# A change to a kernel

A Trainium2 kernel in raw Bass. Each change is traced through the code before it is run; then its result is given, and at the end why.

## The inputs

From the reference program:

~~~python
D_MODEL = 1024
BATCH = 1
SEQ = 256
DEPTH = 2
HEAD_DIM = 64
N_HEADS = D_MODEL // HEAD_DIM
N_MIXERS = 4
GROUP_HEADS = N_HEADS // N_MIXERS
GROUP_WIDTH = GROUP_HEADS * HEAD_DIM
D_FF = 4 * D_MODEL
NORM_EPS = 1e-6
Q_BLOCK = 128
NEG_INF = -1e30
FORCE = 1e30
TINY = 1e-30
N_BUCKETS = 32
MAX_DISTANCE = 128
N_BIAS_HEADS = 3 * GROUP_HEADS
MOBA_BLOCK = 256
MOBA_TOPK = 3
MOBA_Q_CHUNK = 64
NSA_KV_DIM = HEAD_DIM
CMP_LEN = 32
CMP_STRIDE = 16
CMP_HIDDEN = 256
SLC_LEN = 64
SLC_TOPN = 4
WINDOW = 512
DIFF_HALF = HEAD_DIM // 2
SPLIT_SIZES = ((GROUP_WIDTH,) * 3
               + (GROUP_WIDTH,) * 3
               + (GROUP_WIDTH,)
               + (NSA_KV_DIM,) * 6
               + (3 * GROUP_HEADS,)
               + (GROUP_WIDTH,) * 3)
D_IN = sum(SPLIT_SIZES)
GRID_W = 64
CTX_LEN = 256
N_MIXERS_2 = 3
CHUNK = 64
EPS = 1e-6
ALPHA = (2 * DEPTH) ** 0.25
BETA = (8 * DEPTH) ** -0.25
M_INNER = 2 * D_MODEL
M_HEADS = 4
M_DV = M_INNER // M_HEADS
M_DQK = M_DV // 2
def setup_inputs(seed=0):
    out = dict(first_inputs(seed))
    for name, value in second_inputs(seed + 1).items():
        if name != "x":
            out[name + "_2"] = value
    return out
def setup_inputs(seed=0):
    import zlib
    import numpy as np
    out = dict(_drawn_inputs(seed))
    spreads = {}
    factors = {'cmp_pos_k': 8.0,
     'cmp_pos_v': 3.117,
     'diff_lambda': 3.555,
     'ada_b_2': 5.054,
     'ffn_conv_b_2': 8.0,
     'm_conv_b_2': 8.0,
     'm_w_gates_2': 3.162,
     'm_norm_g_2': 8.0,
     'a_w_dq_2': 8.0,
     'a_q_norm_2': 8.0,
     'a_w_uq_2': 8.0,
     'a_w_dkv_2': 3.552,
     'a_kv_norm_2': 8.0,
     'a_w_out_2': 3.721}
    for name, (base, spread) in spreads.items():
        noise = np.random.default_rng([zlib.crc32(name.encode()), seed]).standard_normal(out[name].shape)
        drawn = base * np.exp(spread * noise) if base else spread * noise
        out[name] = jnp.asarray(drawn.astype(out[name].dtype))
    for name, factor in factors.items():
        out[name] = (out[name] * factor).astype(out[name].dtype)
    return out
~~~

## The kernel

This version passes the check below. Parts that the changes do not touch are left out, as marked.

~~~python
import math
from contextlib import ExitStack
import numpy as np
import concourse.bass as bass
from concourse import mybir
P = 128
F32 = mybir.dt.float32
ALU = mybir.AluOpType
ACT = mybir.ActivationFunctionType
AX = mybir.AxisListType.X
D = 1024
KD = D // P
T = 256
T2 = 2 * T
LAT = T
# ... lines 16 to 20 left out
SLOT = 2048
R = 2
# ... lines 23 to 28 stand in the diff
SIDE_W = CMP_W + ADA_W
ALPHA = (2 * DEPTH) ** 0.25
# ... lines 31 to 40 left out
        self.at, self.n = {}, 0
    def add(self, name, count=1):
        self.at[name] = self.n
        self.n += count
    def __call__(self, name, i=0):
        return self.at[name] + i
def units():
# ... lines 48 to 51 left out
    for h in range(4):
        out.append(dict(kind="mb", h=h, q=4 + h // 2, k=6 + h // 2, r=64 * (h % 2), kk=64, v=("vn", 1), bias=h,
                        first=True, last=True, chunk=2 + h // 2, row=64 * (h % 2)))
    for h in range(4):
        for b, kind in enumerate(("cmp", "slc", "win")):
            out.append(dict(kind=kind, h=h, q=8 + h // 2, k=13 + b, r=64 * (h % 2), kk=64, v=(kind, 0), bias=4 + h,
                            first=b == 0, last=b == 2, chunk=4 + h // 2, row=64 * (h % 2), gate=4 * b + h))
    for h in range(4):
        for c in range(2):
            out.append(dict(kind="df", h=h, q=10 + h // 2, k=12 + h // 2, r=64 * (h % 2) + 32 * c, kk=32, v=("vn", 2),
                            bias=8 + h, first=c == 0, last=c == 1, chunk=6 + h // 2, row=64 * (h % 2), c=c))
# ... lines 63 to 66 left out
def params1_layout():
    p = Plan()
    for l in range(DEPTH):
# ... lines 70 to 73 left out
        p.add(("dlam", l), 128)
    p.add("table", 12)
    p.add("strict", 384)
    p.add("cmask", 32)
    p.add("halves", 128)
# ... lines 79 to 84 stand in the diff
        p.add(("subln", l), 1)
        for s in range(2):
            p.add(("ln_g", l, s), KD)
            p.add(("ln_b", l, s), KD)
# ... lines 89 to 95 stand in the diff
    p.add("m_norm", 16)
    p.add("q_norm", 3)
    p.add("kv_norm", 2)
    return p
def consts_layout():
    p = Plan()
    p.add("ident", 128)
    p.add("ones", 128)
    p.add("rope", 256)
# ... lines 105 to 107 left out
    p.add("sums", 2)
    return p
# ... lines 110 to 115 stand in the diff
        self.name, self.tickets, self.K, self.T, self.src, self.natural = name, tickets, K, T_, src, natural
        across = tickets // (T_ // P) * 4 if natural else tickets
# ... lines 118 to 146 left out
def stream_plan():
# ... lines 148 to 176 left out
        w.group(("ffn_in", 1, i), 8 if i < 5 else 4, KD, T, "h", fresh=None if i else 7)
    w.group(("ffn_out", 1), 8, NFF, T, "ffa")
# ... lines 179 to 188 stand in the diff
        n.add(("hid", l))
        n.add(("hidT", l))
        for i in range(NU + 3):
            if i == CMP_AT:
                n.add(("kc", l))
                n.add(("vc", l))
            if i < NU:
# ... lines 196 to 201 stand in the diff
                n.add(("O", l, i - 3))
            elif 0 <= i - 3 < NU:
                n.at[("O", l, i - 3)] = n.at[("O", l, i - 4)]
# ... lines 205 to 209 left out
        n.add(("down", l), 8)
# ... lines 211 to 263 left out
ST = stream_plan()
N = ticket_plan()
# ... lines 266 to 272 left out
    def __call__(self, sem, more=1):
        self.n[id(sem)] = self.n.get(id(sem), 0) + more
        return self.n[id(sem)]
def build(nc, tokens, stream, side, params, params1, consts, onehot, out, scratch):
    with ExitStack() as ctx:
        def sb(name, shape):
            return ctx.enter_context(nc.sbuf_tensor(name, shape, F32))
        def sem(name):
            return ctx.enter_context(nc.semaphore(name))
        bank = [ctx.enter_context(nc.psum_tensor(f"bank{i}", [P, 512], F32)) for i in range(BANKS)]
        ring = sb("ring", [P, R, SLOT])
        ws = ctx.enter_context(nc.sbuf_tensor("ws", [P, 2, 2, SLOT], FR))
        xs = ctx.enter_context(nc.sbuf_tensor("xs", [P, 2, 4 * T], FR))
        slot_full = [sem(f"slot_full{i}") for i in range(R)]
        side_full = [sem(f"side_full{i}") for i in range(SIDE)]
        w_high = sem("weights_high_ready")
        slot_done = sem("slot_done")
# ... lines 290 to 292 left out
        bank_full = [sem(f"bank_full{i}") for i in range(BANKS)]
        bank_free = [sem(f"bank_free{i}") for i in range(BANKS)]
        xT = sb("xT", [P, KD, T2])
        hT = sb("hT", [P, KD, T2])
        par = sb("par", [P, PAR.n])
        con = sb("con", [P, CON.n])
# ... lines 299 to 303 left out
        def region(off, shape):
            n = int(np.prod(shape))
            ap = arena[:, off:off + n]
            if len(shape) == 2:
                ap = ap.rearrange("p (a b) -> p a b", a=shape[0])
            if len(shape) == 3:
                ap = ap.rearrange("p (a b c) -> p a b c", a=shape[0], b=shape[1])
            return ap
        def par_at(name, i=0, n=1):
            return par[:, PAR(name, i):PAR(name, i) + n]
        def con_at(name, n):
            return con[:, CON(name):CON(name) + n]
        ident = con_at("ident", 128)
        ones = con_at("ones", 128)
        o = Plan()
# ... lines 319 to 325 stand in the diff
        x3 = region(o("x3"), (2, 16, 16))
# ... lines 327 to 331 left out
        bias = region(o("bias"), (12, 384))
# ... lines 333 to 336 left out
        lamp = region(o("lamp"), (64,))
# ... lines 338 to 340 left out
        tbuf = region(o("t"), (4, 384))
# ... lines 342 to 348 stand in the diff
        relu = region(o("relu"), (2, 512))
        par1 = region(o("par1"), (PAR1.n,))
        assert o.n <= A1, o.n
        def par1_at(name, i=0, n=1):
            return par1[:, PAR1(name, i):PAR1(name, i) + n]
        halves = par1_at("halves", 0, 128)
# ... lines 355 to 416 left out
        amax_ready = sem("max_ready")
# ... lines 418 to 423 stand in the diff
        cbias_ready = sem("compressed_bias_ready")
# ... lines 425 to 447 left out
        lam_sum = sem("lambda_sums_ready")
        lam_exp = sem("lambda_exp_ready")
        out_copied = sem("out_copied")
        def ps(n, lo=0, hi=512):
            return bank[n % BANKS][:, lo:hi]
# ... lines 453 to 468 left out
            return s_ + 1 < len(ST.split) and ST.split[s_ + 1][0] == ST.split[s_][0] + 1
# ... lines 470 to 506 stand in the diff
                for j in range(CMP_W):
                    for i in range(2):
                        load(first + 2 * j + i)
                    load_side(l, j)
                at = ST.w[("out", l)] + R
                for w in range(first + 2 * CMP_W, at):
                    load(w)
# ... lines 514 to 516 left out
            for c in range(2):
                f = slice(c * T2, c * T2 + T2)
                sp.wait_ge(out_copied, c + 1)
                sp.dma_start(out.rearrange("b (a p) d -> p (b a) d", p=P)[:, :, f], osb[:, :, f]).then_inc(dma_out, 16)
            sp.wait_ge(dma_out, 32)
        @block.tensor
        def _(pe):
            seen = Count()
            mm = nc.tensor.matmul
# ... lines 526 to 531 left out
            def linear(g, first=0, end=None):
                N0 = N(g.name)
                for k in range(first, g.K if end is None else end):
                    w, j, q = g.w0 + k // g.kc, k % g.kc, g.q0 + k
                    if j == 0:
                        pe.wait_ge(slot_done, w + 1)
# ... lines 538 to 541 left out
                    for p in range(g.tickets):
# ... lines 543 to 546 left out
                        for i, (wi, xi) in enumerate(((0, 0), (0, 1), (1, 0))):
                            first, last = k == i == 0, k == g.K - 1 and i == 2
# ... lines 549 to 559 left out
            def summed_tail(g, i, lo):
# ... lines 561 to 578 left out
                pe.wait_ge(slot_done, w + 1)
# ... lines 580 to 606 left out
            def keep_warm(n, at, cols, count):
                if n >= BANKS:
                    pe.wait_ge(bank_free[n % BANKS], n // BANKS)
                for _ in range(count):
                    mm(ps(n, at, at + cols), ones, con[:, 0:cols], start=True, stop=True)
            def sum_squares(n, src, chunks, cols, stationary, by_chunk=False):
# ... lines 613 to 616 left out
                for k in range(chunks):
                    if by_chunk:
# ... lines 619 to 646 stand in the diff
                if n >= BANKS:
                    pe.wait_ge(bank_free[n % BANKS], n // BANKS)
                for j in range(16):
                    for i in range(4):
                        ins = mm(bank[n % BANKS][32 * i:32 * i + 16, 0:P], x3[:, i // 2, j, :], wd[i][:, j, :],
# ... lines 652 to 663 left out
                for i in range(NU + 3):
# ... lines 665 to 696 left out
                    if i <= ADA_W:
# ... lines 698 to 704 left out
                        if i < ADA_W:
                            for k in range(KD):
                                c = 32 * (k % 4)
                                ins = mm(bank[n % BANKS][c:c + 32, 0:T], cs[:, k, :], wd[:, k, :],
                                         start=(k < 4), stop=(k >= 4))
                        if i:
                            if i <= 2:
                                keep_warm(n, 384, 128, 6)
                            pe.wait_ge(mod_rows, seen(mod_rows))
# ... lines 714 to 719 stand in the diff
                        u, n = UNITS[j], N(("PT", l, j))
                        pe.wait_ge(sb_ready if u["kind"] == "sb" else p_ready, seen(sb_ready if u["kind"] == "sb" else p_ready))
# ... lines 722 to 724 left out
                        if u["kind"] == "cmp":
                            for t in range(2):
                                ins = nc.tensor.transpose(bank[n % BANKS][0:16, t * P:(t + 1) * P],
                                                          s[:, 16 * t:16 * t + 16], ident)
# ... lines 729 to 757 left out
                mm(ps(n), halves, relu[:, 0, :], start=True, stop=True).then_inc(bank_full[n % BANKS], 1)
# ... lines 759 to 770 left out
            pe.wait_ge(slot_full[(W("m_gates")) % R], 16 * ((W("m_gates")) // R + 1))
# ... lines 772 to 790 left out
            for h in range(MH):
                for z in range(2):
# ... lines 793 to 796 left out
                    mm(ps(n), ident[f, r:r + 1].to_broadcast([32, P]), rows[f, 0, :], start=True, stop=True).then_inc(bank_full[n % BANKS], 1)
                linear(G("m_qk", h), 0, 4)
                if h:
# ... lines 800 to 803 left out
                    mm(ps(n), ones, mqk[:, 0, :], start=True, stop=True).then_inc(bank_full[n % BANKS], 1)
# ... lines 805 to 827 left out
                for z in range(2):
# ... lines 829 to 832 left out
                    mm(ps(n), ident[f, r:r + 1].to_broadcast([32, P]), rows[f, 2, :], start=True, stop=True).then_inc(bank_full[n % BANKS], 1)
# ... lines 834 to 869 left out
            for i in range(2 * AH + 4):
                if i < 2 * AH:
# ... lines 872 to 879 left out
                    mm(ps(n), qr[0:64, h, t * P:(t + 1) * P], krope[0:64, :], start=False, stop=True).then_inc(bank_full[n % BANKS], 1)
# ... lines 881 to 916 left out
        def _(act_):
# ... lines 918 to 920 left out
            def exp_ln_tables():
# ... lines 922 to 928 stand in the diff
                    i = fed["w"]
                    w = ST.split[i][0]
                    act_.wait_ge(slot_full[w % R], 16 * (w // R + 1))
                    if i >= 2:
                        act_.wait_ge(*chunk_end(ST.split[i - 2][1]))
                    for half in range(2):
                        c = slice(half * SLOT // 2, (half + 1) * SLOT // 2)
                        do(ws[:, i % 2, 0, c], ring[:, w % R, c], ACT.Copy).then_inc(w_high, 1)
                    fed["w"] += 1
            def feed_to(q_):
                while fed["q"] <= q_:
                    q = fed["q"]
                    g, k, _, _, before = ST.chunks[q]
                    s_ = g.s0 + k // g.kc
                    weights_to(s_)
                    if g.src == "ffa":
                        act_.wait_ge(ffa_ready, NFF * g.name[1] + k + 1)
                    elif g.fresh is not None:
                        act_.wait_ge(h_ready, KD * g.fresh + k + 1)
                    if before is not None:
                        act_.wait_ge(*chunk_end(before))
                    do(split_x(q, 0), source(g, k), ACT.Copy).then_inc(x_high, 1)
                    fed["q"] += 1
                    if (k % g.kc == 1 or k == g.K - 1) and follows(s_):
                        weights_to(s_ + 1)
            def feed(g, more=0):
                feed_to(g.q0 + g.K - 1 + more)
            def squares(dst, src):
# ... lines 957 to 982 stand in the diff
                    feed(g, 1)
                    for p in range(g.tickets):
# ... lines 985 to 987 left out
                        if piece < 14:
                            do(qk[:, piece, :], ps(n, 0, T), ACT.Copy).then_inc(bank_free[n % BANKS], 1)
# ... lines 990 to 1002 left out
                for t in range(2):
                    n = N(("nat", l), 2 * t)
                    act_.wait_ge(bank_full[n % BANKS], n // BANKS + 1)
                    do(vn[:, 0:2, t, :], ps(n).rearrange("p (a b) -> p a b", a=2), ACT.Copy).then_inc(bank_free[n % BANKS], 1)
                    n += 1
                    act_.wait_ge(bank_full[n % BANKS], n // BANKS + 1)
                    do(vn[:, 2, t, :], ps(n, 0, T), ACT.Copy)
                    do(vsw[:, t, :], ps(n, T, T + 140), ACT.Copy).then_inc(bank_free[n % BANKS], 1)
                act_.wait_ge(bank_free[N(("nat", l), 1) % BANKS], N(("nat", l), 1) // BANKS + 1)
# ... lines 1012 to 1017 stand in the diff
                    if i == CMP_AT:
                        n = N(("kc", l))
                        act_.wait_ge(bank_full[n % BANKS], n // BANKS + 1)
                        do(kcT, ps(n, 0, 16), ACT.Copy).then_inc(bank_free[n % BANKS], 1)
                        n = N(("vc", l))
                        act_.wait_ge(bank_full[n % BANKS], n // BANKS + 1)
                        do(vc[0:16, :], bank[n % BANKS][0:16, 0:64], ACT.Copy).then_inc(bank_free[n % BANKS], 1)
                    if i < NU:
                        u, s, t = UNITS[i], sbuf[:, i % 3, :], tbuf[:, i % 2, :]
                        act_.wait_ge(logits_ready, seen(logits_ready))
                        if u["kind"] == "sb":
                            do(t, s, ACT.Abs).then_inc(act_own, 1)
                            act_.wait_ge(act_own, own(act_own))
                            do(t, t, ACT.Exp, scale=-1.0).then_inc(act_own, 1)
                            act_.wait_ge(act_own, own(act_own))
                            do(t, t, ACT.Ln, bias=one[:, :]).then_inc(exp_ready, 1)
                        elif u["kind"] == "cmp":
                            do(s[:, 0:16], s[:, 0:16], ACT.Exp, bias=st[:, i, 0:1])
                            do(s[:, 16:32], s[:, 16:32], ACT.Exp, bias=st[:, i, 1:2]).then_inc(exp_ready, 1)
                        else:
                            do(s[:, 0:128], s[:, 0:128], ACT.Exp, bias=st[:, i, 0:1], accum_out=st[:, i, 2:3])
                            do(s[:, 128:384], s[:, 128:384], ACT.Exp, bias=st[:, i, 1:2],
                               accum_out=st[:, i, 3:4]).then_inc(exp_ready, 1)
                    if i < ADA_W:
                        n = N(("ada", l, i))
                        act_.wait_ge(bank_full[n % BANKS], n // BANKS + 1)
                        do(arow[:, i % 2, :], ps(n, 0, T), ACT.Copy).then_inc(mod_rows, 1)
                    if 0 <= i - 1 < NU and UNITS[i - 1]["kind"] == "sb":
# ... lines 1046 to 1051 stand in the diff
                        act_.wait_ge(bank_full[n % BANKS], n // BANKS + 1)
                        if UNITS[j]["kind"] == "cmp":
                            do(ptb[0:16, j % 2, 0:256], bank[n % BANKS][0:16, 0:256], ACT.Copy).then_inc(bank_free[n % BANKS], 1)
                        else:
                            do(ptb[:, j % 2, :], ps(n, 0, 384), ACT.Copy).then_inc(bank_free[n % BANKS], 1)
                    if 0 <= i - 3 < NU and UNITS[i - 3]["last"]:
# ... lines 1058 to 1060 left out
                        do(mixed[half, u["chunk"], :], bank[n % BANKS][half, 0:T], ACT.Copy).then_inc(bank_free[n % BANKS], 1)
# ... lines 1062 to 1069 left out
                for i in range(4):
                    g = G("up", l, i)
                    feed(g, int(i < 3))
                    for p in range(8):
# ... lines 1074 to 1077 left out
                        do(relu[:, (p % 4) // 2, (p % 2) * T:(p % 2 + 1) * T], ps(n, 0, T), ACT.Relu).then_inc(bank_free[n % BANKS], 1)
# ... lines 1079 to 1082 left out
            def scale_residual(fresh, lo, half):
# ... lines 1084 to 1090 left out
                do(x, x, ACT.Copy, scale=ALPHA).then_inc(scaled_ready, 1)
            def centre_tap(dst, n, cols, w, b):
                return do(dst, ps(n, 0, cols), ACT.Identity, scale=w[:, 1:2], bias=b)
            for i in range(5):
                if i < 4:
                    nxt = G("m_up", i)
                for k in range(KD):
                    if i < 4:
                        feed_to(nxt.q0 + k)
                    if i and 1 <= k < 3:
                        for p in range(2 * k - 2, 2 * k):
# ... lines 1102 to 1107 left out
                            do(xm[:, j, :], ps(n), ACT.Copy).then_inc(bank_free[n % BANKS], 1)
# ... lines 1109 to 1118 left out
            do(grow[64:128, 1, :], grow[64:128, 1, :], ACT.Exp, scale=-1.0).then_inc(act_own, 1)
            act_.wait_ge(act_own, own(act_own))
            do(grow[64:128, 1, :], grow[64:128, 1, :], ACT.Ln, bias=one[64:128, :]).then_inc(lng_ready, 1)
            feed_to(G("m_v", 0).q0 + 9)
            act_.wait_ge(rows_ready, seen(rows_ready))
            do(rows[0:64, 1, :], rows[0:64, 1, :], ACT.Exp, scale=-1.0).then_inc(floor_ready, 1)
            for h in range(MH):
                feed(G("m_v", h), 2)
                for t in range(4):
                    n = N(("m_v", h), t)
                    act_.wait_ge(bank_full[n % BANKS], n // BANKS + 1)
                    do(mv[:, t, h * T2:(h + 1) * T2], ps(n), ACT.Copy).then_inc(bank_free[n % BANKS], 1)
                if h == 0:
                    n = N("m_aT")
                    act_.wait_ge(bank_full[n % BANKS], n // BANKS + 1)
                    do(aT.rearrange("p a b -> p (a b)"), ps(n, 0, 256), ACT.Copy).then_inc(bank_free[n % BANKS], 1)
            for h in range(MH):
# ... lines 1136 to 1146 left out
                for j in range(4):
                    n = N(("m_qk", h), j)
                    act_.wait_ge(bank_full[n % BANKS], n // BANKS + 1)
                    (do(mqk[:, j, :], ps(n), ACT.Copy, scale=1.0 if j < 2 else 1.0 / 16)).then_inc(bank_free[n % BANKS], 1)
# ... lines 1151 to 1162 left out
            def layer_norm(i, lo, name, g=None):
# ... lines 1164 to 1178 left out
                for k in range(KD):
# ... lines 1180 to 1184 left out
                    for seg in range(lo // T, 2):
                        t = slice(seg * T, seg * T + T)
                        ins = do(hT[:, k, t], xT[:, k, t], ACT.Identity, scale=fold[:, 1 - seg, k:k + 1],
                                 bias=fold[:, 3 - seg, k:k + 1])
# ... lines 1189 to 1234 left out
            for j in range(3):
                n = N("a_dq", j)
                act_.wait_ge(bank_full[n % BANKS], n // BANKS + 1)
                do(cq[:, j, :], ps(n, 0, T), ACT.Copy).then_inc(bank_free[n % BANKS], 1)
# ... lines 1239 to 1244 left out
            for h in range(AH):
                n = N("a_ukv", h)
                act_.wait_ge(bank_full[n % BANKS], n // BANKS + 1)
                do(kn[:, h, :], ps(n), ACT.Copy).then_inc(bank_free[n % BANKS], 1)
            act_.wait_ge(ckn_ready, 2)
            feed(G("a_v"), 1)
            for t in range(4):
                for c in range(2):
                    n = N("a_v", 2 * t + c)
                    act_.wait_ge(bank_full[n % BANKS], n // BANKS + 1)
                    do(av[:, t, c * T2:(c + 1) * T2], ps(n), ACT.Copy).then_inc(bank_free[n % BANKS], 1)
# ... lines 1256 to 1258 left out
            for h in range(AH):
                n = N(("a_uq", 0), h)
                act_.wait_ge(bank_full[n % BANKS], n // BANKS + 1)
                do(qn[:, h, :], ps(n, 0, T), ACT.Copy).then_inc(bank_free[n % BANKS], 1)
            feed(G("a_uq", 1))
            for i in range(2 * AH + 4):
# ... lines 1265 to 1269 left out
                if 0 <= i - 2 < 2 * AH:
# ... lines 1271 to 1273 left out
                    do(apt[:, (j // 2) % 2, :, (j % 2) * P:(j % 2 + 1) * P], ps(n).rearrange("p (a b) -> p a b", a=4),
                               ACT.Copy).then_inc(bank_free[n % BANKS], 1)
                if i >= 4 and i % 2 == 0 and (i - 4) // 2 < AH:
# ... lines 1277 to 1279 left out
                    do(aoT[:, h, :], ps(n, 0, T), ACT.Copy).then_inc(bank_free[n % BANKS], 1)
# ... lines 1281 to 1299 left out
        def _(dve):
# ... lines 1301 to 1305 left out
            def weights_to(s_):
                while fed["w"] <= s_:
                    i = fed["w"]
                    w = ST.split[i][0]
                    for half in range(2):
                        c = slice(half * SLOT // 2, (half + 1) * SLOT // 2)
                        dve.wait_ge(w_high, 2 * i + half + 1)
                        ins = v.tensor_tensor(ws[:, i % 2, 1, c], ring[:, w % R, c], ws[:, i % 2, 0, c].bitcast(F32), ALU.subtract)
                    ins.then_inc(slot_done, 1)
                    fed["w"] += 1
            def feed_to(q_):
                while fed["q"] <= q_:
                    q = fed["q"]
                    g, k, _, _, before = ST.chunks[q]
                    s_ = g.s0 + k // g.kc
                    weights_to(s_)
                    if g.src == "ffa":
                        dve.wait_ge(ffa_ready, NFF * g.name[1] + k + 1)
                    elif g.fresh is not None:
                        dve.wait_ge(h_ready, KD * g.fresh + k + 1)
                    dve.wait_ge(x_high, q + 1)
                    v.tensor_tensor(split_x(q, 1), source(g, k), split_x(q, 0).bitcast(F32),
                                    ALU.subtract).then_inc(x_done, 1)
                    fed["q"] += 1
                    if (k % g.kc == 1 or k == g.K - 1) and follows(s_):
                        weights_to(s_ + 1)
            def feed(g, more=0):
                feed_to(g.q0 + g.K - 1 + more)
            def normed(gain, g):
                dve.wait_ge(rstd_ready, seen(rstd_ready))
                for k in range(KD + 1):
                    if k < KD:
                        stt(hT[:, k, LAT:], xT[:, k, LAT:], par_at(gain, k), stat[:, 0, 0:T], ALU.mult, ALU.mult
                            ).then_inc(h_ready, 1)
                    if k:
                        feed_to(g.q0 + k - 1)
            v.memset(eps[:, :], EPS).then_inc(small_ready, 1)
            v.memset(one[:, :], 1.0).then_inc(small_ready, 1)
# ... lines 1344 to 1358 stand in the diff
                    v.tensor_scalar(hid[:, 0, :], hid[:, 0, :], 1.0, None, ALU.add).then_inc(dve_own, 1)
                    dve.wait_ge(dve_own, own(dve_own))
                    v.reciprocal(hid[:, 0, :], hid[:, 0, :]).then_inc(dve_own, 1)
# ... lines 1362 to 1374 stand in the diff
                    for b in range(12):
                        feed_to(first + b // 2)
                        v.tensor_copy(bias[:, b, 0:128], hankel[:, b, 0:128][:, ::-1])
                        v.tensor_copy(bias[:, b, 128:384], hankel[:, b, ::-1])
# ... lines 1379 to 1381 left out
                for i in range(2):
# ... lines 1383 to 1394 stand in the diff
                for i in range(4):
                    ins = v.tensor_copy(hrow[:, i, :], bank[n % BANKS][32 * i:32 * i + 16, 0:P])
# ... lines 1397 to 1401 left out
                gx = lamp.rearrange("p (a b) -> p a b", a=4)
# ... lines 1403 to 1405 left out
                dve.wait_ge(dve_own, own(dve_own))
# ... lines 1407 to 1412 stand in the diff
                v.reciprocal(lam[:, 16:40], lam[:, 16:40]).then_inc(dve_own, 1)
                dve.wait_ge(dve_own, own(dve_own))
                gates = lam[:, 16:40].rearrange("p (a b) -> p a b", a=2)
                dve.wait_ge(cbias_ready, 1)
                for i in range(NU + 1):
# ... lines 1418 to 1426 left out
                    if 1 <= i <= ADA_W + 1:
# ... lines 1428 to 1433 left out
                        else:
                            c = 4 * (i - 2)
                            v.tensor_tensor(mod[:, l, c:c + 4], ps(n, T, T + 4), par1_at(("ada_b", l), c, 4), ALU.add).then_inc(bank_free[n % BANKS], 1)
                    if i < NU:
# ... lines 1438 to 1440 left out
                        if u["kind"] == "sb":
                            stt(s, ps(n, 0, 384), scale, par1_at("strict", 0, 384), ALU.mult, ALU.add).then_inc(bank_free[n % BANKS], 1)
# ... lines 1443 to 1449 left out
                        else:
                            stt(s, ps(n, 0, 384), scale, bias[:, u["bias"], :], ALU.mult, ALU.add).then_inc(bank_free[n % BANKS], 1)
# ... lines 1452 to 1455 left out
                    if i >= 1:
# ... lines 1457 to 1459 left out
                        if u["kind"] == "sb":
# ... lines 1461 to 1466 left out
                            v.tensor_tensor(s, s, t, ALU.subtract).then_inc(arg_ready, 1)
                            continue
                        w = 128
                        if u["kind"] == "cmp":
                            w = 16
                            v.tensor_tensor(s[:, 0:32], s[:, 0:32], par1_at("cmask", 0, 32), ALU.mult).then_inc(dve_own, 1)
# ... lines 1473 to 1483 left out
                        if u.get("c"):
                            v.tensor_scalar(st[:, j, 4:6], st[:, j, 4:6], lam[:, 5:6], None, ALU.mult).then_inc(dve_own, 1)
                            dve.wait_ge(dve_own, own(dve_own))
                        end = 32 if u["kind"] == "cmp" else 384
                        v.tensor_scalar(s[:, 0:w], s[:, 0:w], st[:, j, 4:5], None, ALU.mult)
                        v.tensor_scalar(s[:, w:end], s[:, w:end], st[:, j, 5:6], None, ALU.mult).then_inc(p_ready, 1)
# ... lines 1490 to 1499 left out
                stt(m, m, lam[:, 6:7], stat[:, 0, :].rearrange("p (a b) -> p a b", a=2), ALU.mult, ALU.mult).then_inc(dfn_ready, 1)
                dve.wait_ge(dfn_ready, own(dfn_ready))
                feed(G("out", l))
                def residual(name):
                    for g in range(KD):
                        n = N((name, l), g)
                        dve.wait_ge(bank_full[n % BANKS], n // BANKS + 1)
                        v.tensor_tensor(xT[:, g, LAT:], xT[:, g, LAT:], ps(n, 0, T), ALU.add).then_inc(bank_free[n % BANKS], 1)
# ... lines 1508 to 1675 left out
            def folded(i, l, s_, mod_by):
                g, b = par_at(("ln_g", l, s_), 0, KD), par_at(("ln_b", l, s_), 0, KD)
                if mod_by:
                    for seg in range(2):
                        at = 2 * KD * mod_by[1] + 1 - seg
# ... lines 1681 to 1755 left out
            rope = con_at("rope", 256)
# ... lines 1757 to 1802 left out
def pack_constants():
# ... lines 1804 to 1832 left out
    onehot = (np.arange(33)[:, None] == bucket[None, :]).astype(np.float32)
# ... lines 1834 to 1863 left out
        put(("subln", l), np.tile(x["diff_subln"][l], 2)[:, None])
# ... lines 1865 to 1950 left out
def kernel(**inputs):
# ... lines 1952 to 1954 left out
    consts, onehot, strict, cmask = pack_constants()
    stream, side = pack_stream(inputs)
# ... lines 1957 to 1971 left out
~~~

## The check

Each version is built for the chip and then run in the instruction-level simulator with its race detector on. The run must end, and the outputs must be finite and agree with the reference within bounds. A version can fail by a data race, a semaphore race, a deadlock, NaN or inf, wrong values, a read of memory that it has not written, or a refusal by the build. The simulator fills memory that was never written with NaN and refuses most reads of bytes that still belong to an earlier tile. The race detector takes semaphore waits and drains, with what follows from them, as order. Queue order serves between TensorE's matmuls and transposes, except in the row-tile case below; on another engine it does not order a compute instruction's write after an earlier compute instruction's read, whatever the distance. It also counts as data races, when nothing orders them, two engines on one PSUM bank and 32-partition quadrant, reads included; two matmuls from different row tiles of one tiling mode into one bank and quadrant; and two Pool instructions in which different Q7 cores both read or both write the same 16 partitions, the cores being counted from each operand's start partition. A wait on an engine's compute instruction covers its earlier compute instructions. Most reads of SBUF or PSUM bytes last written under another tensor's name are refused, padding included.

## Change 1, to the kernel above

~~~diff
--- before.py
+++ after.py
@@ -23,6 +23,7 @@
 BANKS = 8
 SIDE = 4
 CMP_AT = 4
+CTX_AT = (25, 26, 27, 28)
 SQ_HEADS = DEPTH * (2 * KD + 1) + KD
 CMP_W = 4
 ADA_W = 24
@@ -79,6 +80,7 @@
     return p
 def params_layout():
     p = Plan()
+    p.add("cond", 16)
     for l in range(DEPTH):
         p.add(("g_attn", l), KD)
         p.add(("g_mlp", l), KD)
@@ -89,7 +91,6 @@
         p.add(("fconv_w", l), 3 * NFF)
         p.add(("fconv_b", l), NFF)
     p.add("g_final", KD)
-    p.add("cond", 16)
     p.add("mconv_w", 48)
     p.add("mconv_b", 16)
     p.add("b_gates", 1)
@@ -110,6 +111,8 @@
 PAR = params_layout()
 PAR1 = params1_layout()
 CON = consts_layout()
+CON_HEAD = CON("rope")
+PAR_HEAD = PAR(("ln_g", 0, 0))
 class Group:
     def __init__(self, name, tickets, K, T_, src, natural=False, fresh=None):
         self.fresh = fresh
@@ -179,10 +182,11 @@
     return w
 def ticket_plan():
     n = Plan()
-    n.add("bias")
     n.add("xT", KD)
     for l in range(DEPTH):
         n.add(("rms1", l))
+        if l == 0:
+            n.add("bias")
         for i in range(2):
             n.add(("proj", l, i), 8)
         n.add(("nat", l), 4)
@@ -196,6 +200,8 @@
                 n.add(("S", l, i))
             if i <= ADA_W:
                 n.add(("ada", l, i))
+            if l == 0 and i in CTX_AT:
+                n.add(("xC", i - CTX_AT[0]))
             if 0 <= i - 2 < NU:
                 n.add(("PT", l, i - 2))
             if 0 <= i - 3 < NU and UNITS[i - 3]["first"]:
@@ -319,7 +325,7 @@
         for name, n in (("qk", 16 * T), ("x2", 2 * T), ("x3", 512), ("vn", 6 * T), ("vsw", 280), ("mixed", KD * T),
                         ("act", 32 * T), ("bias", 12 * 384), ("cbias", 128), ("hid", 64), ("hrow", 4 * 128), ("hidg", 64), ("lamp", 64), ("kc", 32), ("vc", 64),
                         ("s", 3 * 384), ("t", 4 * 384), ("pt", 2 * 384), ("st", 8 * NU), ("lam", 64),
-                        ("relu", 2 * 512), ("par1", PAR1.n)):
+                        ("relu", 2 * 512), ("par1", PAR1.n), ("xctx", 2 * D)):
             o.add(name, n)
         qk = region(o("qk"), (16, T))
         x2 = region(o("x2"), (2, T))
@@ -342,7 +348,9 @@
         ptb = region(o("pt"), (2, 384))
         st = region(o("st"), (NU, 8))
         lam = region(o("lam"), (64,))
-        xnat = region(o("act") + 4096, (4, D))
+        xnat = hT.rearrange("p a b -> p (a b)")[:, 0:2 * D].rearrange("p (a b) -> p a b", a=2)
+        xctx = region(o("xctx"), (2, D))
+        oh = qk.rearrange("p a b -> p (a b)")[0:33, 0:512]
         hankel = region(o("s"), (12, T))
         side_slots = region(o("act"), (SIDE, SLOT))
         tz = region(o("mixed"), (4 * 353,)).rearrange("p (a b) -> p a b", a=4)
@@ -418,6 +426,7 @@
         aexp_ready = sem("attention_exp_ready")
         ap_ready = sem("attention_weights_ready")
         dma_x, dma_con, dma_par, dma_oh = sem("dma_x"), sem("dma_con"), sem("dma_par"), sem("dma_onehot")
+        dma_ctx, dma_ident, dma_head, dma_par1 = sem("dma_context"), sem("dma_ident"), sem("dma_head"), sem("dma_par1")
         dma_bv, dma_bias, dma_out = sem("dma_bias_vector"), sem("dma_bias"), sem("dma_out")
         dve_own, act_own = sem("dve_own"), sem("act_own")
         small_ready = sem("small_constants_ready")
@@ -470,37 +479,42 @@
         block = ctx.enter_context(nc.Block())
         @block.sync
         def _(sp):
-            sp.dma_start(con[:, :], consts).then_inc(dma_con, 16)
-            sp.dma_start(par[:, :], params).then_inc(dma_par, 16)
-            sp.dma_start(par1, params1).then_inc(dma_par, 16)
-            sp.dma_start(act.rearrange("p a b -> p (a b)")[0:33, 0:512], onehot).then_inc(dma_oh, 16)
-            sp.dma_start(xnat, tokens.rearrange("(a p) d -> p a d", p=P)).then_inc(dma_x, 16)
-            for i in range(R):
+            rows_of = tokens.rearrange("(a p) d -> p a d", p=P)
+            sp.dma_start(con[:, 0:CON_HEAD], consts[:, 0:CON_HEAD]).then_inc(dma_ident, 16)
+            sp.dma_start(xnat, rows_of[:, 2:4, :]).then_inc(dma_x, 16)
+            sp.dma_start(ring[:, 0, :], stream[0]).then_inc(slot_full[0], 16)
+            sp.dma_start(par[:, 0:PAR_HEAD], params[:, 0:PAR_HEAD]).then_inc(dma_head, 16)
+            sp.dma_start(oh, onehot).then_inc(dma_oh, 16)
+            sp.dma_start(par1, params1).then_inc(dma_par1, 16)
+            for i in range(1, R):
                 sp.dma_start(ring[:, i, :], stream[i]).then_inc(slot_full[i], 16)
+            sp.dma_start(con[:, CON_HEAD:], consts[:, CON_HEAD:]).then_inc(dma_con, 16)
+            sp.dma_start(par[:, PAR_HEAD:], params[:, PAR_HEAD:]).then_inc(dma_par, 16)
+            sp.dma_start(xctx, rows_of[:, 0:2, :]).then_inc(dma_ctx, 16)
+            def load(w):
+                sp.wait_ge(slot_done, w - R + 1)
+                sp.dma_start(ring[:, w % R, :], stream[w]).then_inc(slot_full[w % R], 16)
+            load(R)
             sp.wait_ge(bank_free[N("bias") % BANKS], N("bias") // BANKS + 1)
             sp.dma_start(scratch, relu[0:12, 0, :]).then_inc(dma_bv, 16)
             sp.wait_ge(dma_bv, 16)
-            for k in range(KD):
-                sp.wait_ge(bank_free[N("xT", k) % BANKS], N("xT", k) // BANKS + 1)
             hnd = scratch.tensor
             sp.dma_start(hankel, bass.AP(tensor=hnd, offset=128, ap=[[1, P], [512, 12], [1, T]])).then_inc(dma_bias, 16)
             sp.dma_start(tz, bass.AP(tensor=hnd, offset=4 * 512, ap=[[1, P], [512, 4], [1, 353]])).then_inc(dma_bias, 16)
-            def load(w):
-                sp.wait_ge(slot_done, w - R + 1)
-                sp.dma_start(ring[:, w % R, :], stream[w]).then_inc(slot_full[w % R], 16)
             def load_span(first, end):
-                with sp.Fori(0, (end - first) // R) as turn:
-                    for i in range(R):
-                        sp.wait_ge(slot_done, turn * R + (first + i - R + 1))
-                        sp.dma_start(ring[:, (first + i) % R, :], stream[turn * R + (first + i)]
-                                     ).then_inc(slot_full[(first + i) % R], 16)
+                if end - first >= R:
+                    with sp.Fori(0, (end - first) // R) as turn:
+                        for i in range(R):
+                            sp.wait_ge(slot_done, turn * R + (first + i - R + 1))
+                            sp.dma_start(ring[:, (first + i) % R, :], stream[turn * R + (first + i)]
+                                         ).then_inc(slot_full[(first + i) % R], 16)
                 for w in range(end - (end - first) % R, end):
                     load(w)
             def load_side(l, j):
                 n = N(("rms1", l)) if j < SIDE else N(("hid", l)) if j < SIDE + CMP_W else N(("ada", l, j - SIDE - CMP_W))
                 sp.wait_ge(bank_full[n % BANKS], n // BANKS + 1)
                 sp.dma_start(side_slots[:, side_at(j), :], side[SIDE_W * l + j]).then_inc(side_full[side_at(j)], 16)
-            at = R
+            at = R + 1
             for l in range(DEPTH):
                 first = ST.w[("proj", l, 0)] + 4
                 load_span(at, first)
@@ -619,28 +633,26 @@
                         pe.wait_ge(sq_ready, seen(sq_ready))
                     ins = mm(ps(n, 0, cols), stationary, src(k), start=(k == 0), stop=(k == chunks - 1))
                 ins.then_inc(bank_full[n % BANKS], 1)
-            pe.wait_ge(dma_con, 16)
-            pe.wait_ge(dma_par, 32)
-            pe.wait_ge(dma_oh, 16)
-            oh = act.rearrange("p a b -> p (a b)")[0:33, 0:512]
-            n = N("bias")
-            if n >= BANKS:
-                pe.wait_ge(bank_free[n % BANKS], n // BANKS)
-            mm(bank[n % BANKS][0:12, :], par1[0:33, PAR1("table"):PAR1("table") + 12], oh, start=True, stop=True).then_inc(bank_full[n % BANKS], 1)
+            pe.wait_ge(dma_ident, 16)
             pe.wait_ge(dma_x, 16)
             for k in range(KD):
                 n = N("xT", k)
-                if n >= BANKS:
-                    pe.wait_ge(bank_free[n % BANKS], n // BANKS)
-                for t in range(4):
+                for t in range(2):
                     ins = nc.tensor.transpose(ps(n, t * P, (t + 1) * P), xnat[:, t, k * P:(k + 1) * P], ident)
                 ins.then_inc(bank_full[n % BANKS], 1)
             for l in range(DEPTH):
                 sum_squares(N(("rms1", l)), lambda k: act[:, k, :], KD, T, ones, True)
-                keep_warm(N(("proj", l, 0)), T, T, 4 if l else 8)
+                if l == 0:
+                    n = N("bias")
+                    pe.wait_ge(dma_par1, 16)
+                    pe.wait_ge(dma_oh, 16)
+                    pe.wait_ge(bank_free[n % BANKS], n // BANKS)
+                    mm(bank[n % BANKS][0:12, :], par1[0:33, PAR1("table"):PAR1("table") + 12], oh, start=True, stop=True).then_inc(bank_full[n % BANKS], 1)
+                keep_warm(N(("proj", l, 0)), T, T, 4 if l else 3)
                 for i in range(2):
                     linear(G("proj", l, i))
                 linear(G("nat", l), 0, 6)
+                pe.wait_ge(dma_con, 16)
                 pe.wait_ge(x3_ready, seen(x3_ready))
                 n = N(("hid", l))
                 wd = [side_weights(l, i, 16) for i in range(4)]
@@ -714,6 +726,16 @@
                             for g in range(2):
                                 ins = mm(ps(n, T + 2 * g, T + 2 * g + 2), arow[:, (i - 1) % 2, g * P:(g + 1) * P],
                                          con_at("strips", 2), start=True, stop=True)
+                        ins.then_inc(bank_full[n % BANKS], 1)
+                    if l == 0 and i in CTX_AT:
+                        j = i - CTX_AT[0]
+                        n = N(("xC", j))
+                        pe.wait_ge(dma_ctx, 16)
+                        pe.wait_ge(bank_free[n % BANKS], n // BANKS)
+                        for c in range(2):
+                            for t in range(2):
+                                ins = nc.tensor.transpose(ps(n, (2 * c + t) * P, (2 * c + t + 1) * P),
+                                                          xctx[:, t, (2 * j + c) * P:(2 * j + c + 1) * P], ident)
                         ins.then_inc(bank_full[n % BANKS], 1)
                     if 0 <= i - 2 < NU:
                         j = i - 2
@@ -922,7 +944,6 @@
                 act_.preload_act_table_set("natural_log_exp_and_others")
             exp_ln_tables()
             act_.wait_ge(small_ready, 3)
-            act_.wait_ge(dma_par, 32)
             fed = {"w": 0, "q": 0}
             def weights_to(s_):
                 while fed["w"] <= s_:
@@ -957,26 +978,24 @@
                 do(dst, src, ACT.Square).then_inc(sq_ready, 1)
             def norm_squares(name):
                 for k in range(KD):
-                    if name:
-                        act_.wait_ge(bank_free[N(name, k) % BANKS], N(name, k) // BANKS + 1)
+                    act_.wait_ge(bank_free[N(name, k) % BANKS], N(name, k) // BANKS + 1)
                     squares(act[:, k, :], xT[:, k, LAT:])
             def rstd(n, cols, count):
                 act_.wait_ge(bank_full[n % BANKS], n // BANKS + 1)
                 do(stat[:, 1, 0:cols], ps(n, 0, cols), ACT.Ln, bias=eps[:, :], scale=1.0 / count).then_inc(bank_free[n % BANKS], 1)
                 act_.wait_ge(bank_free[n % BANKS], n // BANKS + 1)
                 do(stat[:, 0, 0:cols], stat[:, 1, 0:cols], ACT.Exp, scale=-0.5).then_inc(rstd_ready, 1)
-            act_.wait_ge(bank_full[N("bias") % BANKS], N("bias") // BANKS + 1)
-            do(relu[0:12, 0, :], bank[N("bias") % BANKS][0:12, :], ACT.Copy).then_inc(bank_free[N("bias") % BANKS], 1)
-            for k in range(KD):
-                act_.wait_ge(bank_full[N("xT", k) % BANKS], N("xT", k) // BANKS + 1)
-                do(xT[:, k, :], ps(N("xT", k)), ACT.Copy).then_inc(bank_free[N("xT", k) % BANKS], 1)
-            act_.wait_ge(bank_free[N("xT", KD - 1) % BANKS], N("xT", KD - 1) // BANKS + 1)
             for l in range(DEPTH):
-                norm_squares(("down", l - 1) if l else None)
+                norm_squares(("down", l - 1) if l else "xT")
+                if l == 0:
+                    weights_to(0)
                 rstd(N(("rms1", l)), T, D)
-                act_.wait_ge(lam_sum, seen(lam_sum))
-                do(lam[:, 2:4], lam[:, 0:2], ACT.Exp).then_inc(lam_exp, 1)
                 if l == 0:
+                    feed_to(2)
+                    n = N("bias")
+                    act_.wait_ge(bank_full[n % BANKS], n // BANKS + 1)
+                    do(relu[0:12, 0, :], bank[n % BANKS][0:12, :], ACT.Copy).then_inc(bank_free[n % BANKS], 1)
+                    act_.wait_ge(dma_head, 16)
                     do(hid[:, 0, :], par_at("cond", 0, 16), ACT.Exp, scale=-1.0).then_inc(cond_exp, 1)
                 for i in range(2):
                     g = G("proj", l, i)
@@ -1012,6 +1031,8 @@
                 act_.wait_ge(bank_free[N(("nat", l), 3) % BANKS], N(("nat", l), 3) // BANKS + 1)
                 do(lam[:, 16:40].rearrange("p (a b) -> p a b", a=2), vsw[:, :, 128:140], ACT.Exp, scale=-1.0
                    ).then_inc(gate_exp, 1)
+                act_.wait_ge(lam_sum, seen(lam_sum))
+                do(lam[:, 2:4], lam[:, 0:2], ACT.Exp).then_inc(lam_exp, 1)
                 act_.wait_ge(gelu_arg, l + 1)
                 do(hid, hidg, ACT.Exp, scale=-2.0 * math.sqrt(2.0 / math.pi)).then_inc(gelu_exp, 1)
                 for i in range(NU + 3):
@@ -1046,6 +1067,12 @@
                         s = sbuf[:, (i - 1) % 3, :]
                         act_.wait_ge(arg_ready, seen(arg_ready))
                         do(s, s, ACT.Exp).then_inc(sb_ready, 1)
+                    if l == 0 and i in CTX_AT:
+                        j = i - CTX_AT[0]
+                        n = N(("xC", j))
+                        act_.wait_ge(bank_full[n % BANKS], n // BANKS + 1)
+                        do(xT[:, 2 * j:2 * j + 2, 0:LAT], ps(n).rearrange("p (a b) -> p a b", a=2), ACT.Copy
+                           ).then_inc(bank_free[n % BANKS], 1)
                     if 0 <= i - 2 < NU:
                         j = i - 2
                         n = N(("PT", l, j))
@@ -1344,15 +1371,13 @@
             v.memset(cs[:, :, :], 0.0).then_inc(small_ready, 1)
             v.memset(cbias, NEG).then_inc(dve_own, 1)
             dve.wait_ge(dve_own, own(dve_own))
-            dve.wait_ge(dma_par, 32)
-            dve.wait_ge(dma_con, 16)
+            for k in range(KD):
+                n = N("xT", k)
+                dve.wait_ge(bank_full[n % BANKS], n // BANKS + 1)
+                v.tensor_copy(xT[:, k, LAT:], ps(n, 0, T)).then_inc(bank_free[n % BANKS], 1)
+            dve.wait_ge(dma_head, 16)
             for l in range(DEPTH):
                 lam_init = 0.8 - 0.6 * math.exp(-0.3 * l)
-                dl = par1_at(("dlam", l), 0, 128).rearrange("p (a b c) -> p a b c", a=2, b=2)
-                prod = lamp.rearrange("p (a c) -> p a c", a=2)
-                v.tensor_tensor(prod, dl[:, :, 0, :], dl[:, :, 1, :], ALU.mult).then_inc(dve_own, 1)
-                dve.wait_ge(dve_own, own(dve_own))
-                v.tensor_reduce(lam[:, 0:2], prod, AX, ALU.add).then_inc(lam_sum, 1)
                 normed(("g_attn", l), G("proj", l, 0))
                 if l == 0:
                     dve.wait_ge(cond_exp, 1)
@@ -1362,13 +1387,6 @@
                     dve.wait_ge(dve_own, own(dve_own))
                     v.tensor_tensor(cs[:, :, 0:2], par_at("cond", 0, 16).rearrange("p (a b) -> p a b", a=KD),
                                     hid[:, 0, :].rearrange("p (a b) -> p a b", a=KD), ALU.mult).then_inc(cs_ready, 1)
-                dve.wait_ge(lam_exp, seen(lam_exp))
-                v.tensor_tensor(lam[:, 4:5], lam[:, 3:4], lam[:, 2:3], ALU.subtract).then_inc(dve_own, 1)
-                dve.wait_ge(dve_own, own(dve_own))
-                v.tensor_scalar(lam[:, 5:6], lam[:, 4:5], -lam_init, None, ALU.add).then_inc(dve_own, 1)
-                dve.wait_ge(dve_own, own(dve_own))
-                v.tensor_scalar(lam[:, 6:7], par_at(("subln", l)), 1.0 - lam_init, None, ALU.mult).then_inc(dve_own, 1)
-                dve.wait_ge(dve_own, own(dve_own))
                 if l == 0:
                     first = G("proj", l, 0).q0 + KD
                     dve.wait_ge(dma_bias, 32)
@@ -1383,12 +1401,20 @@
                     feed(G("proj", l, i), 1)
                 feed_to(G("nat", l).q0 + 2)
                 dve.wait_ge(bank_free[N(("proj", l, 1), 7) % BANKS], N(("proj", l, 1), 7) // BANKS + 1)
+                dve.wait_ge(dma_par1, 16)
+                dve.wait_ge(dma_par, 16)
+                dve.wait_ge(dma_con, 16)
                 for b in range(2):
                     xv = x2[:, b, :].rearrange("p (c j e) -> p e j c", j=8, e=2)
                     v.tensor_copy(x3[:, b, 0:8, 0:CMP_N], xv[:, 0, :, 0:15])
                     v.tensor_copy(x3[:, b, 8:16, 0:CMP_N], xv[:, 0, :, 1:16])
                     ins = v.tensor_copy(x3[:, b, :, 15], par1_at(("pos", l), 16 * b, 16))
                 ins.then_inc(x3_ready, 1)
+                dl = par1_at(("dlam", l), 0, 128).rearrange("p (a b c) -> p a b c", a=2, b=2)
+                prod = lamp.rearrange("p (a c) -> p a c", a=2)
+                v.tensor_tensor(prod, dl[:, :, 0, :], dl[:, :, 1, :], ALU.mult).then_inc(dve_own, 1)
+                dve.wait_ge(dve_own, own(dve_own))
+                v.tensor_reduce(lam[:, 0:2], prod, AX, ALU.add).then_inc(lam_sum, 1)
                 feed(G("nat", l))
                 n = N(("hid", l))
                 dve.wait_ge(bank_full[n % BANKS], n // BANKS + 1)
@@ -1407,6 +1433,11 @@
                 v.tensor_scalar(hidg, hidg, 0.044715, 1.0, ALU.mult, ALU.add).then_inc(dve_own, 1)
                 dve.wait_ge(dve_own, own(dve_own))
                 v.tensor_tensor(hidg, hidg, gx, ALU.mult).then_inc(gelu_arg, 1)
+                dve.wait_ge(lam_exp, seen(lam_exp))
+                v.tensor_tensor(lam[:, 4:5], lam[:, 3:4], lam[:, 2:3], ALU.subtract)
+                v.tensor_scalar(lam[:, 6:7], par_at(("subln", l)), 1.0 - lam_init, None, ALU.mult).then_inc(dve_own, 1)
+                dve.wait_ge(dve_own, own(dve_own))
+                v.tensor_scalar(lam[:, 5:6], lam[:, 4:5], -lam_init, None, ALU.add)
                 dve.wait_ge(gate_exp, seen(gate_exp))
                 v.tensor_scalar(lam[:, 16:40], lam[:, 16:40], 1.0, None, ALU.add).then_inc(dve_own, 1)
                 dve.wait_ge(dve_own, own(dve_own))
~~~

### Trace

1. The diff in order.
- Constants and layouts: adds `CTX_AT`; `cond` moves to column 0 of `par`; `CON_HEAD` and `PAR_HEAD` are split points.
- Tickets: `bias` follows `rms1`; four `xC` tickets are added in layer 0.
- Arena: `xctx` adds 2048 floats. `xnat` moves into `hT`, `oh` into `qk`.
- Semaphores: `dma_ctx`, `dma_ident`, `dma_head`, `dma_par1`.
- Sync: loads are split and reordered, `load(R)` comes early, `load_span` gets a guard, `at = R + 1`.
- PE: latent transposes first, bias matmul after `rms1`, `dma_con` wait later, context transposes at i = 25..28.
- ACT: start-up copies go, `weights_to(0)` and `feed_to(2)` come early, `lam` exponent later, `xC` copies added.
- DVE: copies latent `xT`; lambda work moves past `x3`.

2. Tickets. `xT` takes 0..7, `rms1` 8 (bank 0), `bias` 9 (bank 1), `proj` starts at 10 (bank 2). Transposes for tickets 0..7 need no wait. The bias matmul waits `bank_free[1] >= 1`, given by the DVE copy of k=1. ACT waits `bank_full[1] >= 2`, and sync waits `bank_free[1] >= 2`. `keep_warm` at ticket 10 waits `bank_free[2] >= 1`. Only the intended increments can meet these.

3. Layout of tokens. `rows_of[:, 2:4]` are tokens 256..511; t=0,1 land in columns 0:256 of each bank, and DVE puts them at `xT[:, k, LAT:]`. For `xC`, column (2c+t)*128 goes to chunk 2j+c, token block t. j=0..3 covers chunks 0..7, so `xT[:, :, 0:LAT]` is filled once.

4. Does `xnat` inside `hT` clash with `normed`? It covers flat columns 0..2047, so k=0..3. DVE first waits all eight `bank_full` values, each on a last transpose, before writing `hT`. The name is still `hT`, and its DMA is waited by PE.

5. Does `oh` in `qk` clash? PE waits `dma_oh` and `dma_par1`. ACT writes `qk` pieces only after waiting for the bias matmul's `bank_full`. That wait orders write after read.

6. Split of `con`. Ident and ones are 128 each, so `CON_HEAD` is 256. `keep_warm` reads `con[:, 0:256]`, exactly the head. Printed PE reads of `strips` come after `pe.wait_ge(dma_con, 16)`.

7. Split of `par`. The head holds cond, both gains and subln of layer 0. DVE waits `dma_head` before `g_attn`; ACT waits it before `cond`. Layer 1 and later constants follow DVE's `dma_par` wait. ACT lost its own `dma_par` wait, but `lam_sum` is incremented by DVE after that wait and ACT waits on it in layer 0. `par1` on DVE is first read after `dma_par1` in the printed lines; the earlier `dma_bias` chain also passes through PE's `dma_par1` wait.

8. Start-up cycle? ACT squares wait `bank_free[k] >= 1` from DVE; PE sums; ACT gives `rstd_ready`. ACT `weights_to(0)` needs only slot 0. `feed_to(2)` needs `h_ready` 1..3 and weight slot 1. DVE performs stt 0, stt 1, feed 0, stt 2, feed 1, stt 3, feed 2, matched by `x_high` 1..3 and `w_high` 1..4. PE's bias matmul needs none of those feeds. ACT frees bias and issues `cond_exp`, before feeding the rest. DVE's `cond_exp` wait after `normed` is therefore met.

9. Sync's part: `load(2)` waits `slot_done >= 1`, from DVE's first weights. Bias free, scratch write and its wait follow; then hankel and tz. `load_span(3, 4)` has a count of 1, below R, so no loop, and `range(3, 4)` loads 3. None needs work behind slot 3. `relu` is read by DMA after `bank_free`.

10. Removed sync waits on `xT`: hankel lies in s/t/pt and tz in `mixed`; neither overlaps the new `xnat` in `hT`. Side slots in `act` still wait for `rms1`'s `bank_full[0] >= 2`, after PE read the squares.

11. Lambda on DVE. `prod` has one increment and one own wait. lam[4:5] carries none, lam[6:7] carries one; the wait covers both before lam[5:6] reads lam[4:5]. lam[5:6] is covered by the wait after the gate addition. Counts balance.

12. Suspicion: `tensor_reduce` reads `lamp`, and `gx` writes `lamp` later on the same engine. Queue order does not close this. DVE fed nat only to chunk 2 before the reduce; chunks 3..5 come in the later `feed`. PE's `linear(G("nat", l), 0, 6)` precedes the `hid` matmuls, and its use of chunk 5 depends on DVE's later feed (the wait lines in `linear` are partly left out). DVE waits `hid`'s `bank_full` before `gx`, which returns that order. The reduce is covered.

13. ACT/DVE lambda cycle? ACT waits `lam_sum`, issued before `feed(G("nat", l))`, then gives `lam_exp`, then waits `gelu_arg`. DVE gives `gelu_arg`, then waits `lam_exp`. No cycle. In layer 1, ACT's write to lam[2:4] follows the new `lam_sum`, hence DVE's old read.

14. `xC` tickets. NU is 28 if the left-out units are the four sb heads. At i=25 the order is S, xC, PT, O in the plan, as in PE. Ticket x = xC(0) has x-8 = S23, freed by DVE at trip 23. Then PT23 is x+1, O22 x+2, S26 x+3, whose predecessor is O20 at x-5, freed by ACT at trip 24. At 28, S and ada are absent. Density is no higher than in the ada trips, and PE and ACT take xC before PT alike.

15. `xctx` is DMA-written once, waited by PE. ACT writes context halves untouched by layer 0's printed latent reads. fp32 transposes into fp32 PSUM are legal, and the last one's increment covers four.

16. Space: `xctx` adds 8 KiB. `A1` and several tensors are left out, so neither the assert nor the total can be settled. This is the main residual risk.

17. Weighing: no printed race, cycle or wrong index remains. The riskiest new access is DVE writing `hT` over `xnat`; `dve.wait_ge(bank_full[n % BANKS], n // BANKS + 1)` closes it. The forecast is a pass, with the arena limit as the remaining doubt.

Verdict before the run: it passes the check (chance of passing: 82 in 100).

### Result

The version passed the check.

## Why change 1 passed

A near version deadlocked:

~~~text
DeadlockException: Deadlock detected!
simulate(): machine quiescent with 53 timeline(s) still parked — deadlock:
  core 0 I-14777: parked on SemWait { wait: SyncWait { sync_type: semaphore, id: 110, ant_name: Some("chunk_multiplied"), wait_mode: sem_ge_imm, wait_value: Some(2), wait_reg: None }, receive_overhead_ns: 8 }
  core 0 I-18893: parked on SemWait { wait: SyncWait { sync_type: semaphore, id: 162, ant_name: Some("squares_ready"), wait_mode: sem_ge_imm, wait_value: Some(43), wait_reg: None }, receive_overhead_ns: 35 }
[cut]
~~~

From that version to this one:

~~~diff
--- before.py
+++ after.py
@@ -992,5 +992,5 @@
                 rstd(N(("rms1", l)), T, D)
                 if l == 0:
-                    feed_to(3)
+                    feed_to(2)
                     n = N("bias")
                     act_.wait_ge(bank_full[n % BANKS], n // BANKS + 1)
~~~

The tightest place is ACT's early `feed_to(2)` in front of the bias copy. The moved `bias` holds ticket 9, bank 1. The first `proj` group has tickets 10..17, and 17 is again bank 1, so PE can finish chunk 0 only after ACT's `bank_free` increment on the bias copy. The group's wait in `linear` is left out; this is its ticket arithmetic.

A full slot of 2048 columns holds 2 chunks for 8 tickets of 128, so `g.kc` is 2. With `feed_to(2)`, chunk 1 calls `weights_to(1)`, where `i >= 2` is false, and chunk 2 fails `k % g.kc == 1`. ACT reaches the bias copy.

With `feed_to(3)`, chunk 3 passes that test and calls `weights_to(2)`. There `act_.wait_ge(*chunk_end(ST.split[i - 2][1]))` asks for chunks 0 and 1 multiplied. That matches the message: "chunk_multiplied", `wait_value: Some(2)`, I-14777, likely ACT's. PE waits for the bias copy queued behind that wait: a cycle. The parked "squares_ready" wait is likely downstream; its owner is not shown. The rule comes from the code, each engine's own order and its waits; the message confirms the starved semaphore.

On a chip. No chip run of this version is shown, and a pass in the simulator leaves that open.

The trace in hindsight. The forecast was right. Step 8 comes nearest: it places the bias copy behind `feed_to(2)` and counts `w_high` to 4, which is correct, but it never asks what PE's first group needs from that copy or why the limit is 2. Step 2 stops at proj "starts at 10 (bank 2)" and does not reach ticket 17 in bank 1. Step 17 names the `hT` overwrite as riskiest, while the near version broke on the feed depth. The pass settles step 16's arena doubt. Step 14 rested on the left-out sb units, step 12 partly on left-out waits in `linear`.

To carry over. When an operand feed is moved in front of a copy that frees a PSUM bank, find the first fed chunk whose buffer reuse waits on PE, and check whether PE's group needs that same bank before it can finish.
